# A change to a kernel

A Trainium2 kernel in Tile. Each change is traced through the code before it is run; then its result is given, and at the end why.

## The inputs

From the reference program:

~~~python
D_MODEL = 1024
BATCH = 1
SEQ = 1024
DEPTH = 2
D_MIX = D_MODEL
CONV_WIDTH = D_MIX // 4
CONV_GROUPS = 4
CONV_K = 31
MLA_HEADS = 8
MLA_NOPE = 64
MLA_ROPE = 32
MLA_QK = MLA_NOPE + MLA_ROPE
MLA_V = 64
MLA_WIDTH = MLA_HEADS * MLA_V
Q_LORA = 768
KV_LORA = 256
ROPE_THETA = 10000.0
Q_BLOCK = 128
SG_WIDTH = D_MIX - CONV_WIDTH - MLA_WIDTH
SG_HEADS = 4
SG_HEAD_DIM = SG_WIDTH // SG_HEADS
SG_CHUNK = 128
IN_SIZES = (CONV_WIDTH, CONV_WIDTH, CONV_WIDTH,
            Q_LORA, KV_LORA, MLA_ROPE, MLA_WIDTH,
            SG_WIDTH, SG_WIDTH, SG_WIDTH)
IN_COLS = 3 * CONV_WIDTH + Q_LORA + KV_LORA + MLA_ROPE + MLA_WIDTH + 3 * SG_WIDTH
EPS = 1e-6
kernel_name = 'hybrid_conv_mla_sgu_parallel_heads'
_drawn_inputs = setup_inputs
def setup_inputs(seed: int = 0) -> dict:
    key = jax.random.key(seed)
    ks = jax.random.split(key, 24)
    f32 = jnp.float32
    def nrm(k, shape, scale):
        return jax.random.normal(k, shape, f32) * scale
    def gain(k, shape):
        return 1.0 + 0.02 * jax.random.normal(k, shape, f32)
    L = DEPTH
    return {
        'x': jax.random.normal(ks[0], (BATCH, SEQ, D_MODEL), f32),
        'norm_g': gain(ks[1], (L, D_MODEL)),
        'w_in': nrm(ks[2], (L, D_MODEL, IN_COLS), D_MODEL ** -0.5),
        'conv_w': nrm(ks[3], (L, CONV_K, CONV_WIDTH), CONV_K ** -0.5),
        'conv_b': nrm(ks[4], (L, CONV_WIDTH), 0.01),
        'conv_ln_g': gain(ks[5], (L, CONV_WIDTH)),
        'conv_ln_b': nrm(ks[6], (L, CONV_WIDTH), 0.01),
        'conv_pw_w': nrm(ks[7], (L, CONV_WIDTH, CONV_WIDTH), CONV_WIDTH ** -0.5),
        'conv_pw_b': nrm(ks[8], (L, CONV_WIDTH), 0.01),
        'q_norm_g': gain(ks[9], (L, Q_LORA)),
        'w_uq': nrm(ks[10], (L, Q_LORA, MLA_HEADS * MLA_QK), Q_LORA ** -0.5),
        'kv_norm_g': gain(ks[11], (L, KV_LORA)),
        'w_ukv': nrm(ks[12], (L, KV_LORA, MLA_HEADS * (MLA_NOPE + MLA_V)), KV_LORA ** -0.5),
        'qk_q_g': gain(ks[13], (L, MLA_QK)),
        'qk_k_g': gain(ks[14], (L, MLA_QK)),
        'sg_ln_g': gain(ks[15], (L, SG_WIDTH)),
        'sg_ln_b': nrm(ks[16], (L, SG_WIDTH), 0.01),
        'sg_w': nrm(ks[17], (L, SG_HEADS, SG_CHUNK, SG_CHUNK), SG_CHUNK ** -0.5),
        'sg_b': 1.0 + nrm(ks[18], (L, SG_HEADS, SG_CHUNK), 0.1),
        'branch_norm_g': gain(ks[19], (L, D_MIX)),
        'w_out': nrm(ks[20], (L, D_MIX, D_MODEL), D_MIX ** -0.5),
    }
def setup_inputs(seed=0):
    import zlib
    import numpy as np
    out = dict(_drawn_inputs(seed))
    spreads = {}
    factors = {'conv_b': 5.094,
     'conv_ln_g': 4.318,
     'conv_ln_b': 8.0,
     'conv_pw_b': 5.572,
     'q_norm_g': 4.163,
     'qk_q_g': 4.172,
     'qk_k_g': 4.588,
     'sg_ln_g': 8.0,
     'sg_ln_b': 27.406,
     'branch_norm_g': 2.699}
    for name, (base, spread) in spreads.items():
        noise = np.random.default_rng([zlib.crc32(name.encode()), seed]).standard_normal(out[name].shape)
        drawn = base * np.exp(spread * noise) if base else spread * noise
        out[name] = __import__('jax').numpy.asarray(drawn.astype(out[name].dtype))
    for name, factor in factors.items():
        out[name] = (out[name] * factor).astype(out[name].dtype)
    return out
~~~

## The kernel

This version passes the check below. Parts that the changes do not touch are left out, as marked.

~~~python
import heapq
from contextlib import ExitStack
import numpy as np
import concourse.bass as bass
import concourse.tile as tile
from concourse import mybir
from concourse._compat import with_exitstack
F32 = mybir.dt.float32
F32R = mybir.dt.float32r
BF16 = mybir.dt.bfloat16
AF = mybir.ActivationFunctionType
ALU = mybir.AluOpType
AX = mybir.AxisListType
PSUM = bass.MemoryType.PSUM
DRAM = bass.MemoryType.DRAM
P = 128
S = 1024
D = 1024
NT = S // P
KC = D // P
L = 2
CW = 256
TAPS = 31
H = 8
NOPE = 64
ROPE = 32
DQK = NOPE + ROPE
DV = 64
MW = H * DV
QL = 768
KVL = 256
SW = 256
SH = 4
SD = SW // SH
EPS = 1e-6
MASKED = -1e30
C_A, C_GLU, C_ZC, C_CQ, C_CKV, C_KR, C_ZM, C_U, C_V, C_ZS = (
    0, 256, 512, 768, 1536, 1792, 1824, 2336, 2592, 2848)
UNITS = [
# ... lines 40 to 52 left out
PIECES = []
# ... lines 54 to 59 left out
PIECE_OFF = np.concatenate([[0], np.cumsum([k * n for _, k, n in PIECES])]).tolist()
W_TOT = PIECE_OFF[-1]
W_MAX = max(k * n for _, k, n in PIECES)
PC_CW, PC_CB, PC_LG, PC_LB, PC_SB, PC_QN, PC_KVN, PC_QG, PC_KG = (
    0, 62, 64, 66, 68, 72, 78, 80, 81)
PC_N = 82
PR_NG, PR_BG, PR_SLG, PR_SLB, PR_PB, PR_QR, PR_KR = (
    0, 1024, 2048, 2304, 2560, 2816, 2880)
PR_N = 2944
K_ID, K_MASK, K_CC, K_SS = 0, 128, 256, 512
K_N = 768
class Flow:
    def __init__(self):
        self.t = 0.0
        self.heap = []
        self.n = 0
        self.fill = []
        self.fill_t = 0.0
    def at(self, dt, fn):
        heapq.heappush(self.heap, (self.t + dt, self.n, fn))
        self.n += 1
    def step(self):
        while self.heap and self.heap[0][0] <= self.t:
            heapq.heappop(self.heap)[2]()
        while self.fill and self.fill_t <= self.t:
            dt, fn = self.fill.pop(0)
            self.fill_t += dt
            fn()
    def add_fill(self, dt, fns):
        if not self.fill:
            self.fill_t = max(self.fill_t, self.t)
        self.fill += [(dt, f) for f in fns]
    def drain(self):
        while self.heap or self.fill:
            if self.heap and (not self.fill or self.heap[0][0] <= self.fill_t):
                due, _, fn = heapq.heappop(self.heap)
                self.t = max(self.t, due)
                fn()
            else:
                self.t = max(self.t, self.fill_t)
                self.step()
@with_exitstack
def hybrid_trunk(ctx, tc, x, w, pc, pr, sgw, pww, cst, out):
    nc = tc.nc
    flow = Flow()
    def open_pool(name, side, bufs=1, **kw):
        cm = tc.tile_pool(name=name, bufs=bufs, side=side, reuse_waits="tile", **kw)
        return cm, cm.__enter__()
    def close_pool(cm):
        cm.__exit__(None, None, None)
    cp = ctx.enter_context(tc.tile_pool(name="cp", bufs=1, side="left"))
    wp = ctx.enter_context(tc.tile_pool(name="wp", bufs=1, side="left"))
    ps = ctx.enter_context(tc.tile_pool(name="ps", bufs=1, space=PSUM))
    dr = ctx.enter_context(tc.tile_pool(name="dr", bufs=1, space=DRAM))
    def bank(name):
        return ps.tile([P, 512], F32, tag="b1", bufs=4, name=name)
    def bank2(name):
        return ps.tile([P, 1024], F32, tag="b2", bufs=2, name=name)
    def mm(o, lhsT, rhs, start, stop):
        n, m = rhs.free_size(), lhsT.free_size()
        per = 4 if rhs.dtype == F32 else 1
        flow.t += max(per * n / 2400 + 0.0025, 0.107 * m / 128)
        nc.tensor.matmul(o, lhsT=lhsT, rhs=rhs, start=start, stop=stop)
    def mm3(o, lhs, rhs, start, stop):
        (lh, ll), (rh, rl) = lhs, rhs
        mm(o, lh, rh, start, False)
        mm(o, lh, rl, False, False)
        mm(o, ll, rh, False, stop)
    def tr(o, in_):
        flow.t += 0.109
        k = in_.shape[0]
        nc.tensor.transpose(out=o, in_=in_, identity=ident[:k, :k])
    def split(hi, lo, src):
        nc.scalar.copy(hi, src)
        nc.vector.tensor_tensor(out=lo, in0=src, in1=hi.bitcast(F32), op=ALU.subtract)
    def split_gain(hi, lo, src, gain):
        nc.scalar.activation(hi, src, AF.Identity, scale=gain)
        nc.vector.scalar_tensor_tensor(out=lo, in0=src, scalar=gain, in1=hi.bitcast(F32),
                                       op0=ALU.mult, op1=ALU.subtract)
    def rsqrt(out_, in_):
        nc.gpsimd.tensor_tensor(out=out_, in0=in_, in1=mhalf[:, :in_.shape[-1]], op=ALU.pow)
    def bc_mid(ap, n):
        return ap.unsqueeze(1).broadcast_to([ap.shape[0], n, ap.shape[-1]])
    def bc_last(ap, n):
        return ap.unsqueeze(2).broadcast_to([ap.shape[0], ap.shape[1], n])
    NP = len(PIECES)
    SLOTS, RAWS = 4, 2
    raws, parts = {}, {}
    def piece_dma(n):
        if n >= L * NP:
            return
        l, j = divmod(n, NP)
        _, k, nn = PIECES[j]
        sz = k * nn
        raws[n] = wp.tile([P, W_MAX], F32, tag="raw", bufs=RAWS, name=f"raw{n}")
        nc.sync.dma_start(raws[n][:, :sz], w[l, :, PIECE_OFF[j]:PIECE_OFF[j] + sz])
    def piece_split(n, eng=None, eng_hi=None):
        if n >= L * NP:
            return
        _, k, nn = PIECES[n % NP]
        sz = k * nn
        raw = raws.pop(n)
        wt = wp.tile([P, 2, W_MAX], F32R, tag="w", bufs=SLOTS, name=f"w{n}")
        if eng_hi:
            eng_hi.tensor_copy(wt[:, 0, :sz], raw[:, :sz])
        elif n % NP < 24:
            nc.scalar.copy(wt[:, 0, :sz], raw[:, :sz])
        else:
            nc.vector.tensor_copy(wt[:, 0, :sz], raw[:, :sz])
        (eng or nc.gpsimd).tensor_tensor(out=wt[:, 1, :sz], in0=raw[:, :sz],
                                         in1=wt[:, 0, :sz].bitcast(F32), op=ALU.subtract)
        parts[n] = [wt[:, s, :sz].rearrange("p (k n) -> p k n", n=nn) for s in (0, 1)]
        piece_dma(n + RAWS)
    WARM = 14
    VN_LAG = (18.0, 0.0)
    pending = []
    def next_split():
        if pending:
            n = pending.pop(0)
            name = PIECES[n % NP][0] if n < L * NP else ""
            fast = name in ("UQ0", "UQ1", "WO1", "V")
            piece_split(n, nc.vector if fast else None)
    def piece_done(n):
        pending.append(n + SLOTS)
        if PIECES[(n + SLOTS) % NP][0] != "WO0":
            flow.at(0.3, next_split)
    def late_splits():
        for n in list(pending):
            pending.pop(0)
            _, k, nn = PIECES[n % NP]
            sz = k * nn
            raw = raws.pop(n)
            wt = wp.tile([P, 2, W_MAX], F32R, tag="w", bufs=SLOTS, name=f"w{n}")
            nc.vector.tensor_copy(wt[:, 0, :sz], raw[:, :sz])
            yield
            for q in range(4):
# ... lines 196 to 198 left out
                if q == 3:
                    parts[n] = [wt[:, s, :sz].rearrange("p (k n) -> p k n", n=nn) for s in (0, 1)]
                    piece_dma(n + RAWS)
                yield
    class Unit:
        def __init__(self, l, name):
            js = [j for j, p_ in enumerate(PIECES) if p_[0] == name]
            self.base, self.kk, self.n = l * NP + js[0], PIECES[js[0]][1], len(js)
        def get(self, k):
            n = self.base + k // self.kk
            while n not in parts:
                next_split()
            hi, lo = parts[n]
            return hi[:, k % self.kk, :], lo[:, k % self.kk, :]
        def used(self, k, last):
            if last and (k + 1) % self.kk == 0:
                piece_done(self.base + k // self.kk)
    xmid = dr.tile([S, D], F32, name="xmid")
    yside = [dr.tile([S, CW + SW], F32, name=f"yside{l}") for l in range(L)]
    def layer_consts(l):
        pcs = cp.tile([P, PC_N], F32, tag="pcs", name=f"pcs{l}", bufs=2)
        nc.sync.dma_start(pcs, pc[l])
        rg = cp.tile([P, 128], F32, tag="rg", name=f"rg{l}")
        nc.sync.dma_start(rg, pr[l, PR_QR:PR_N].partition_broadcast(P))
        bgr = cp.tile([P, D], F32, tag="bgr", name=f"bgr{l}")
        nc.sync.dma_start(bgr, pr[l, PR_BG:PR_BG + D].partition_broadcast(P))
        dpc = cp.tile([P, 68], F32, tag="dpc", name=f"dpc{l}", bufs=2)
        nc.vector.tensor_scalar(dpc[:, 0:62], pcs[:, PC_CW:PC_CW + 62], 0.5, None, op0=ALU.mult)
        nc.vector.tensor_scalar(dpc[:, 62:66], pcs[:, PC_LG:PC_LG + 4], 0.5, None, op0=ALU.mult)
        nc.vector.tensor_tensor(out=dpc[:, 66:67], in0=pcs[:, PC_QG:PC_QG + 1],
                                in1=pcs[:, PC_KG:PC_KG + 1], op=ALU.mult)
        return pcs, rg, bgr, dpc
    def s0_load(l, i, pool):
        xt = pool.tile([P, D], F32, tag="xt", bufs=5, name=f"xt{l}_{i}")
        nc.sync.dma_start(xt, (x if l == 0 else xmid)[i * P:(i + 1) * P, :])
        return xt
    def s0_norm(l, i, xt, ng, pool, parts=1):
        jk = pool.tile([P, D], BF16, tag="s0jk", name="s0jk")
        st = pool.tile([P, 2], F32, tag="s0st", bufs=4, name=f"s0st{l}_{i}")
        nc.scalar.activation(jk, xt, AF.Square, accum_out=st[:, 0:1])
        nc.vector.tensor_scalar(st[:, 0:1], st[:, 0:1], 1.0 / D, EPS, op0=ALU.mult, op1=ALU.add)
        rsqrt(st[:, 1:2], st[:, 0:1])
        for q in range(parts):
            c = slice(q * D // parts, (q + 1) * D // parts)
            nc.vector.scalar_tensor_tensor(out=xt[:, c], in0=xt[:, c], scalar=st[:, 1:2],
                                           in1=ng[:, c], op0=ALU.mult, op1=ALU.mult)
        return xt
    def to_chan(src, dst, t0, name, halves=1):
        chan_of([src[:, k * P:(k + 1) * P] for k in range(KC)], dst, t0, name, halves)
    def chan_of(blocks, dst, t0, name, halves=1):
        n = KC // halves
        for k0 in range(0, KC, n):
            pt = bank2(name) if halves == 1 else bank(f"{name}_{k0}")
            for k in range(n):
                tr(pt[:, k * P:(k + 1) * P], blocks[k0 + k])
            split(dst[:, 0, k0:k0 + n, t0:t0 + P], dst[:, 1, k0:k0 + n, t0:t0 + P],
                  pt.rearrange("p (k t) -> p k t", t=P))
    ng = None
    h0_cm, h0p = open_pool("hT0_0", "left")
    hT = [h0p.tile([P, 2, KC, 512], F32R, name="hT0_0")]
    ng = h0p.tile([P, D], F32, name="ng")
    h1_cm, h1p = open_pool("hT1_0", "left")
    hT.append(h1p.tile([P, 2, KC, 512], F32R, name="hT1_0"))
    s_cm, sp = open_pool("S0", "right")
    a_cm, ap_ = open_pool("A0", "right")
    x_first = [s0_load(0, 0, sp)]
    nc.sync.dma_start(ng, pr[0, PR_NG:PR_NG + D].partition_broadcast(P))
    cst_sb = cp.tile([P, K_N], F32, name="cst_sb")
    nc.sync.dma_start(cst_sb[:, 0:256], cst[:, 0:256])
    piece_dma(0)
    piece_dma(1)
    x_first += [s0_load(0, i, sp) for i in range(1, 5)]
    mhalf = cp.tile([P, 64], F32, name="mhalf")
    nc.vector.memset(mhalf, -0.5)
    phalf = cp.tile([P, 8], F32, name="phalf")
    nc.vector.memset(phalf, 0.5)
    ones = cp.tile([P, 2], F32, name="ones")
# ... lines 276 to 279 left out
    zero_b = cp.tile([P, P], BF16, name="zero_b")
    nc.gpsimd.memset(zero_b, 0.0)
    warm = bank("warm")
    for _ in range(WARM):
        nc.tensor.matmul(warm.rearrange("p (a b) -> p a b", b=P), lhsT=zero_b,
                         rhs=bc_mid(zero_b, 4), start=True, stop=True)
    ident_b = cp.tile([P, P], BF16, name="ident_b")
    mask_b = cp.tile([P, P], BF16, name="mask_b")
    def late_consts():
        nc.sync.dma_start(cst_sb[:, 256:], cst[:, 256:])
        nc.vector.tensor_copy(ident_b, ident)
        nc.vector.tensor_copy(mask_b, cst_sb[:, K_MASK:K_MASK + P])
        return layer_consts(0)
    for l in range(L):
        last = l == L - 1
        if l > 0:
            h1_cm, h1p = open_pool(f"hT1_{l}", "left")
            hT.append(h1p.tile([P, 2, KC, 512], F32R, name=f"hT1_{l}"))
            a_cm, ap_ = open_pool(f"A{l}", "right")
        def hsel(i):
            t = hT[i // 4]
            t0 = (i % 4) * P
            return lambda k: (t[:, 0, k, t0:t0 + P], t[:, 1, k, t0:t0 + P])
        def tok(o, un, i, n, final):
            flow.step()
            hk = hsel(i)
            for k in range(KC):
                (hh, _), (wh, wl) = hk(k), un.get(k)
                mm(o, hh, wh[:, :n], k == 0, False)
                mm(o, hh, wl[:, :n], False, False)
            for k in range(KC):
                mm(o, hk(k)[1], un.get(k)[0][:, :n], False, k == KC - 1)
                un.used(k, final)
        def tok_pairs(name, done, before=None):
            un = Unit(l, name)
            for p in range(4):
                o = None
                for t in (0, 1):
                    if before:
                        before(2 * p + t)
                    o = o if t else bank(f"{name}_{l}_{p}")
                    tok(o[:, t * 256:(t + 1) * 256], un, 2 * p + t, 256, p == 3 and t == 1)
                done(p, o)
        def chan(un, c0, half, final, name):
            flow.step()
            o = bank(name)
            t = hT[half]
            for k in range(KC):
                wh, wl = un.get(k)
                mm3(o, (wh[:, c0:c0 + P], wl[:, c0:c0 + P]), (t[:, 0, k, :], t[:, 1, k, :]),
                    k == 0, k == KC - 1)
                un.used(k, final)
            return o
        pair = lambda o: o.rearrange("p (t c) -> p t c", c=256)
        vn = [ap_.tile([P, NT, SW], F32R, tag="vnzc", name=f"vn{l}")]
        ug = ap_.tile([P, NT, SW], F32, name=f"ug{l}")
        rows = ap_.tile([P, 3, 256], F32, name=f"rows{l}")
        slg, slb, pwb = (rows[:, n, :] for n in range(3))
        sgm = ap_.tile([P, SH, P], F32, name=f"sgm{l}")
        pwt = ap_.tile([P, 2, CW], F32, name=f"pwt{l}")
        def layer_norm_stats(srcs, mv, rstd):
            for t, s_ in enumerate(srcs):
                b6 = ap_.tile([P, 6], F32, tag="b6", bufs=4, name="b6")
                nc.vector.bn_stats(b6, s_)
                nc.vector.bn_aggr(mv[:, t, :], b6)
            nc.vector.tensor_scalar(rstd, mv[:, :, 1], EPS, None, op0=ALU.add)
            rsqrt(rstd, rstd)
        def v_done(p, o):
            vg = ap_.tile([P, 2, SW], F32, tag="e2k", bufs=5, name=f"vg{l}_{p}")
            nc.scalar.activation(vg, pair(o), AF.Gelu_apprx_tanh)
            def rest():
                mv = ap_.tile([P, 2, 2], F32, tag="mv", bufs=4, name="mv")
                rstd = ap_.tile([P, 2], F32, tag="rstd", bufs=4, name="rstd")
                layer_norm_stats([vg[:, 0, :], vg[:, 1, :]], mv, rstd)
                for t in (0, 1):
                    nc.vector.tensor_scalar(vg[:, t, :], vg[:, t, :], mv[:, t, 0:1],
                                            rstd[:, t:t + 1], op0=ALU.subtract, op1=ALU.mult)
                flow.at(VN_LAG[l], gains)
            def gains():
                nc.gpsimd.tensor_tensor(out=vg, in0=vg, in1=bc_mid(slg, 2), op=ALU.mult)
                nc.gpsimd.tensor_tensor(out=vg, in0=vg, in1=bc_mid(slb, 2), op=ALU.add)
                if p % 2 == 0:
                    vn.append(sp.tile([P, NT // 2, SW], F32R, tag="xt", bufs=5, name=f"vl{l}_{p}"))
                hi, lo = vn[0][:, 2 * p:2 * p + 2, :], vn[-1][:, p % 2 * 2:p % 2 * 2 + 2, :]
                nc.scalar.copy(hi, vg)
                nc.gpsimd.tensor_tensor(out=lo, in0=vg, in1=hi.bitcast(F32), op=ALU.subtract)
            flow.at(0.8, rest)
        def rows_load():
            nc.sync.dma_start(rows, pr[l, PR_SLG:PR_QR].rearrange("(n c) -> n c", c=256)
                              .partition_broadcast(P))
            nc.sync.dma_start(sgm, sgw[l])
            nc.sync.dma_start(pwt, pww[l])
        if l == 0:
            xts = dict(enumerate(x_first))
            hs0 = {0: s0_norm(0, 0, xts.pop(0), ng, sp, 2)}
            piece_split(0, eng_hi=nc.vector)
            to_chan(hs0.pop(0), hT[0], 0, "pth0_0", 2)
            piece_split(1, nc.vector)
            hs0[1] = s0_norm(0, 1, xts.pop(1), ng, sp)
            consts = []
            def before(i):
                if i + 1 < NT:
                    to_chan(hs0.pop(i + 1), hT[(i + 1) // 4], (i + 1) % 4 * P, f"pth0_{i + 1}")
                for j in ([2] if i == 0 else [3, 4] if i == 1 else [i + 3]):
                    if j < NT:
                        hs0[j] = s0_norm(0, j, xts.pop(j), ng, sp)
                if i + 5 < NT:
                    xts[i + 5] = s0_load(0, i + 5, sp)
                if i == 1:
                    piece_split(2)
                if i == 3:
                    rows_load()
                    consts.append(late_consts())
                    piece_split(3)
            tok_pairs("V", v_done, before)
            cs = consts[0]
        else:
            rows_load()
            def s0_rest(i):
                to_chan(hs1[i], hT[1], i % 4 * P, f"pth{l}_{i}")
            def s0_last():
                xt = s0_load(l, 7, sp)
                def norm():
                    hs1[7] = s0_norm(l, 7, xt, ng, sp)
                    flow.at(2.5, lambda: s0_rest(7))
                flow.at(2.5, norm)
            s0_last()
            for i in range(4, 7):
                flow.at(1.0 + 1.5 * (i - 4), lambda i=i: s0_rest(i))
            tok_pairs("V", v_done)
        pcs, rg, bgr, dpc = cs
        qrg, krg = rg[:, 0:64], rg[:, 64:128]
        accs = []
        for ct in (0, 1):
            yp = ap_.tile([P, TAPS - 1 + S], F32, tag="yp", bufs=2, name=f"yp{l}_{ct}")
            nc.gpsimd.memset(yp[:, :TAPS - 1], 0.0)
            un = Unit(l, f"A{ct}")
            for half in (0, 1):
                g_ps = chan(un, 128, half, False, f"glu{l}_{ct}{half}")
                tg = ap_.tile([P, 512], F32, tag="e2k", bufs=5, name="tg")
                nc.scalar.activation(tg, g_ps, AF.Tanh, scale=0.5)
                a_ps = chan(un, 0, half, half == 1, f"a{l}_{ct}{half}")
                c0 = TAPS - 1 + half * 512
                nc.vector.scalar_tensor_tensor(out=yp[:, c0:c0 + 512], in0=tg, scalar=1.0, in1=a_ps,
                                               op0=ALU.add, op1=ALU.mult)
            acc = ap_.tile([P, S], F32, tag="acc", bufs=2, name=f"acc{l}_{ct}")
            accs.append(acc)
            def tap(j, ct=ct, yp=yp, acc=acc):
                wc = dpc[:, ct * TAPS + j:ct * TAPS + j + 1]
                if j == 0:
                    nc.vector.tensor_scalar(acc, yp[:, 0:S], wc, pcs[:, PC_CB + ct:PC_CB + ct + 1],
                                            op0=ALU.mult, op1=ALU.add)
                else:
                    nc.vector.scalar_tensor_tensor(out=acc, in0=yp[:, j:j + S], scalar=wc, in1=acc,
                                                   op0=ALU.mult, op1=ALU.add)
            flow.add_fill(1.45, [lambda j=j, f=tap: f(j) for j in range(TAPS)])
        nc.gpsimd.affine_select(out=sgm, in_=sgm, pattern=[[0, SH], [1, P]],
                                compare_op=ALU.is_ge, fill=0.0, base=0, channel_multiplier=-1)
        sgs = sp.tile([P, 2, SH, P], F32R, tag="xt", bufs=5, name=f"sgs{l}")
        nc.scalar.copy(sgs[:, 0], sgm)
        nc.gpsimd.tensor_tensor(out=sgs[:, 1], in0=sgm, in1=sgs[:, 0].bitcast(F32), op=ALU.subtract)
        def u_done(p, o):
            nc.scalar.activation(ug[:, 2 * p:2 * p + 2, :], pair(o), AF.Gelu_apprx_tanh)
        tok_pairs("U", u_done)
        def mix(g):
            o = bank(f"mix{l}_{g}")
            o3 = o.rearrange("p (c d) -> p c d", d=SD)
            gc = slice(g * SD, (g + 1) * SD)
            mm(o3, sgs[:, 0, g, :], vn[0][:, :, gc], True, False)
            for q in (0, 1):
                mm(o3[:, q * 4:q * 4 + 4, :], sgs[:, 0, g, :], vn[1 + q][:, :, gc], False, False)
            mm(o3, sgs[:, 1, g, :], vn[0][:, :, gc], False, True)
            nc.vector.scalar_tensor_tensor(out=ug[:, :, gc], in0=o3,
                                           scalar=pcs[:, PC_SB + g:PC_SB + g + 1],
                                           in1=ug[:, :, gc], op0=ALU.add, op1=ALU.mult)
        def silu2(o, dst, shape):
            t = ap_.tile(shape, F32, tag="e2k", bufs=5, name="tz")
            nc.scalar.activation(t, o, AF.Tanh, scale=0.5)
            nc.vector.scalar_tensor_tensor(out=dst, in0=t, scalar=1.0, in1=o,
                                           op0=ALU.add, op1=ALU.mult)
        def branch_out(y, i0, c0):
            st = ap_.tile([P, 4], F32, tag="bst", bufs=4, name="bst")
            jk = ap_.tile([P, 256], F32, tag="jk", bufs=1, name="jk")
            for t in (0, 1):
                nc.scalar.activation(jk, y[:, t, :], AF.Square, accum_out=st[:, t:t + 1])
            def rest():
                nc.vector.tensor_scalar(st[:, 0:2], st[:, 0:2], 1.0 / 256, 4.0 * EPS,
                                        op0=ALU.mult, op1=ALU.add)
                rsqrt(st[:, 2:4], st[:, 0:2])
                g0 = 0 if c0 == 0 else CW + MW
                for t in (0, 1):
                    nc.vector.scalar_tensor_tensor(
                        out=y[:, t, :], in0=y[:, t, :], scalar=st[:, 2 + t:3 + t],
                        in1=bgr[:, g0:g0 + 256], op0=ALU.mult, op1=ALU.mult)
                dst = yside[l][i0 * P:(i0 + 2) * P, c0:c0 + 256].rearrange("(t p) c -> p t c", p=P)
                flow.at(1.5, lambda: nc.sync.dma_start(dst, y))
            flow.at(1.0, rest)
        def zs_done(p, o):
            zz = ap_.tile([P, 512], F32, tag="e2k", bufs=5, name="zz")
            silu2(o, zz, [P, 512])
            u = ug[:, 2 * p:2 * p + 2, :]
            nc.gpsimd.tensor_tensor(out=u, in0=u, in1=pair(zz), op=ALU.mult)
            flow.at(3.0, lambda: branch_out(u, 2 * p, CW))
        def zs_before(i):
            if i in (0, 1):
                mix(2 * i)
                mix(2 * i + 1)
        tok_pairs("ZS", zs_done, zs_before)
        zc = ap_.tile([P, NT, CW], F32, tag="vnzc", name=f"zc{l}")
        def zc_done(p, o):
            silu2(o, zc[:, 2 * p:2 * p + 2, :].rearrange("p t c -> p (t c)"), [P, 512])
        tok_pairs("ZC", zc_done)
        def conv_norm(p):
# ... lines 493 to 497 left out
            mv = ap_.tile([P, 2, 2], F32, tag="mv", bufs=4, name="mvc")
            rstd = ap_.tile([P, 2], F32, tag="rstd", bufs=4, name="rstdc")
            layer_norm_stats([o[:, :256], o[:, 256:]], mv, rstd)
            nt = ap_.tile([P, 2, CW], F32, tag="nt", bufs=1, name="nt")
            for t in (0, 1):
                nc.vector.tensor_scalar(nt[:, t, :], o[:, t * 256:(t + 1) * 256], mv[:, t, 0:1],
                                        rstd[:, t:t + 1], op0=ALU.subtract, op1=ALU.mult)
            flow.at(4.5, lambda: conv_swish(p, nt))
        def conv_swish(p, nt):
            b = bank(f"cb{l}_{p}")
# ... lines 508 to 510 left out
            sT = ap_.tile([P, 2, 256], F32, tag="sT", bufs=1, name="sT")
            th = ap_.tile([P, 2, 256], F32, tag="th", bufs=1, name="th")
# ... lines 513 to 519 left out
            nc.vector.scalar_tensor_tensor(out=sT, in0=th, scalar=1.0, in1=sT,
                                           op0=ALU.add, op1=ALU.mult)
            if not pws:
                pws.append(parts_of(pwt, "pws", nc.gpsimd))
            ss = parts_of(sT, f"ss{p}", nc.vector)
            flow.at(4.0, lambda: conv_point(p, ss))
        pws = []
        def parts_of(a, name, eng):
            t = sp.tile([P, 2, 2, 256], F32R, tag="xt", bufs=5, name=f"{name}_{l}")
            nc.scalar.copy(t[:, 0], a)
            eng.tensor_tensor(out=t[:, 1], in0=a, in1=t[:, 0].bitcast(F32), op=ALU.subtract)
            return t
        def conv_point(p, ss):
            y = bank(f"cy{l}_{p}")
            pw = pws[0]
            for t in (0, 1):
                for ct in (0, 1):
                    mm3(y[:, t * 256:(t + 1) * 256], [ss[:, a, ct, t * P:(t + 1) * P] for a in (0, 1)],
                        (pw[:, 0, ct, :], pw[:, 1, ct, :]), ct == 0, ct == 1)
            yc = ap_.tile([P, 2, CW], F32, tag="yc", bufs=2, name="yc")
            nc.vector.scalar_tensor_tensor(out=yc, in0=pair(y), scalar=0.5, in1=bc_mid(pwb, 2),
                                           op0=ALU.mult, op1=ALU.add)
            nc.gpsimd.tensor_tensor(out=yc, in0=yc, in1=zc[:, 2 * p:2 * p + 2, :], op=ALU.mult)
            flow.at(2.5, lambda: branch_out(yc, 2 * p, 0))
        flow.add_fill(5.5, [lambda p=p: conv_norm(p) for p in range(4)])
        zsm = cp.tile([P, NT, MW], F32, tag="zsm", name=f"zsm{l}")
        kr = cp.tile([P, NT, ROPE], F32, tag="kr", name=f"kr{l}")
        def zm_done(p, o):
            silu2(pair(o), zsm[:, 2 * p:2 * p + 2, 0:256], [P, 2, 256])
# ... lines 549 to 559 left out
        cqT = cpool.tile([P, 2, 6, S], F32R, name=f"cqT{l}")
        ms = cp.tile([P, 2, NT], F32, tag="ms", name=f"ms{l}")
        def latent(o, dst, c, half, gcol, first, acc):
            tk = slice(half * 512, (half + 1) * 512)
            split_gain(dst[:, 0, c, tk], dst[:, 1, c, tk], o, gcol)
            if first:
                nc.scalar.activation(acc, o, AF.Square)
            else:
                sq = cpool.tile([P, 512], F32, tag="sq", bufs=2, name="sq")
                nc.scalar.activation(sq, o, AF.Square)
                nc.gpsimd.tensor_tensor(out=acc, in0=acc, in1=sq, op=ALU.add)
        def mean_sq(which, half, acc, n):
            o = bank(f"ms{l}_{which}{half}")
            for t in range(4):
                mm(o[:, 2 * t:2 * t + 1], acc[:, t * P:(t + 1) * P], ones[:, 0:1], True, True)
            src = o[:, 0:8].rearrange("p (t two) -> p t two", two=2)[:, :, 0]
            nc.vector.tensor_scalar(ms[:, which, half * 4:half * 4 + 4], src, 1.0 / n, EPS,
                                    op0=ALU.mult, op1=ALU.add)
        c2_cm, c2pool = open_pool(f"C2_{l}", "right")
        ckvT = c2pool.tile([P, 2, 2, S], F32R, name=f"ckvT{l}")
        tabs = [cpool.tile([P, NT, ROPE], F32, name=f"tab{n}_{l}") for n in (0, 1)]
        krs = cpool.tile([P, NT, ROPE], F32, name=f"krs{l}")
        krot = cpool.tile([P, NT, ROPE], F32, name=f"krot{l}")
        rkv = cpool.tile([P, NT], F32, name=f"rkv{l}")
        skv = cpool.tile([P, NT], F32, name=f"skv{l}")
        qeps = cpool.tile([P, NT], F32, name=f"qeps{l}")
        keps = cpool.tile([P, NT], F32, name=f"keps{l}")
        def tables(gg):
            nc.gpsimd.tensor_tensor(out=tabs[0], in0=cc, in1=bc_mid(gg[:, 0:32], NT), op=ALU.mult)
            nc.gpsimd.tensor_tensor(out=tabs[1], in0=ss_, in1=bc_mid(gg[:, 32:64], NT), op=ALU.mult)
        def key_prep():
            tables(krg)
            nc.scalar.activation(krs, kr, AF.Square)
            nc.vector.tensor_reduce(out=keps, in_=krs, axis=AX.X, op=ALU.add)
            nc.vector.tensor_scalar(keps, keps, DQK * EPS, None, op0=ALU.add)
            nc.gpsimd.tensor_tensor(out=krot, in0=kr, in1=tabs[0], op=ALU.mult)
            for a, b in ((0, 16), (16, 0)):
                nc.gpsimd.tensor_tensor(out=krs[:, :, a:a + 16], in0=kr[:, :, b:b + 16],
                                        in1=tabs[1][:, :, a:a + 16], op=ALU.mult)
            nc.gpsimd.tensor_tensor(out=krot, in0=krot, in1=krs, op=ALU.add)
            tables(qrg)
        def kv_scales():
            rsqrt(rkv, ms[:, 0, :])
            nc.gpsimd.tensor_tensor(out=skv, in0=ms[:, 0, :], in1=phalf, op=ALU.pow)
            nc.vector.tensor_tensor(out=keps, in0=keps, in1=ms[:, 0, :], op=ALU.mult)
        flow.at(3.0, key_prep)
        un = Unit(l, "CKV")
        for half in (0, 1):
            acc = c2pool.tile([P, 512], F32, tag="sqa", bufs=2, name="sqkv")
# ... lines 609 to 614 left out
        for u in range(3):
            un = Unit(l, f"CQ{u}")
            for half in (0, 1):
                for c in (0, 1):
                    o = chan(un, c * P, half, half == 1 and c == 1, f"cq{l}_{u}{c}{half}")
                    if sqq is None:
                        sqq = [c2pool.tile([P, 512], F32, tag="sqa", bufs=2, name=f"sqq{n}")
# ... lines 622 to 630 left out
        ksb = qp.tile([P, NT, H, DQK], F32, name=f"ksb{l}")
        vsb = qp.tile([P, NT, MW], F32, name=f"vsb{l}")
        qsb = qp.tile([P, NT, H, DQK], F32, name=f"qsb{l}")
        def key_out(i, kps):
            sq = cpool.tile([P, 512], F32, tag="sq", bufs=2, name="sqk")
# ... lines 636 to 639 left out
            kst = cpool.tile([P, 2, H], F32, tag="kst", bufs=3, name="kst")
# ... lines 641 to 644 left out
            def scale():
                nc.vector.tensor_tensor(out=kn, in0=kn, in1=bc_last(kst[:, 0, :], NOPE),
                                        op=ALU.mult)
                nc.vector.tensor_scalar(kst[:, 1, :], kst[:, 0, :], skv[:, i:i + 1], None,
                                        op0=ALU.mult)
                nc.vector.tensor_tensor(out=ksb[:, i, :, NOPE:DQK], in0=bc_mid(krot[:, i, :], H),
                                        in1=bc_last(kst[:, 1, :], ROPE), op=ALU.mult)
# ... lines 652 to 669 left out
        def query_out(u, i, o):
            hs = slice(4 * u, 4 * u + 4)
            o3 = o[:, :384].rearrange("p (h d) -> p h d", d=DQK)
            sq = cpool.tile([P, 512], F32, tag="sq", bufs=2, name="sqq_")
# ... lines 674 to 676 left out
            qs = cpool.tile([P, 4], F32, tag="qs", bufs=3, name="qs")
# ... lines 678 to 681 left out
            t2 = cpool.tile([P, 4, ROPE], F32, tag="t2", bufs=2, name="t2")
            def scale():
                nc.vector.tensor_tensor(out=qsb[:, i, hs, :], in0=qsb[:, i, hs, :],
                                        in1=bc_last(qs, DQK), op=ALU.mult)
                for a, b in ((0, 16), (16, 0)):
                    nc.gpsimd.tensor_tensor(out=t2[:, :, a:a + 16], in0=qr[:, :, b:b + 16],
                                            in1=bc_mid(tabs[1][:, i, a:a + 16], 4), op=ALU.mult)
                flow.at(1.0, rot)
            def rot():
                nc.vector.tensor_tensor(out=qr, in0=qr, in1=bc_mid(tabs[0][:, i, :], 4), op=ALU.mult)
                nc.vector.tensor_tensor(out=qr, in0=qr, in1=t2, op=ALU.add)
            flow.at(2.3, scale)
        uq = [Unit(l, "UQ0"), Unit(l, "UQ1")]
        def query(u, i):
            tk = slice(i * P, (i + 1) * P)
            flow.step()
            o = bank(f"qps{l}_{u}{i}")
            for k in range(6):
                mm3(o[:, :384], (cqT[:, 0, k, tk], cqT[:, 1, k, tk]), uq[u].get(k), k == 0, k == 5)
                uq[u].used(k, i == NT - 1)
            query_out(u, i, o)
# ... lines 703 to 709 left out
        def side_load(i, conv, sgu):
            tk = slice(i * P, (i + 1) * P)
            nc.sync.dma_start(conv, yside[l][tk, 0:CW])
            nc.sync.dma_start(sgu, yside[l][tk, CW:])
        def mla_norm(i, ym, pool):
            st = pool.tile([P, 2], F32, tag="yst", bufs=4, name="yst")
            nc.scalar.activation(ym, zsm[:, i, :], AF.Square, accum_out=st[:, 0:1])
            nc.vector.tensor_scalar(st[:, 0:1], st[:, 0:1], 1.0 / MW, 4.0 * EPS,
                                    op0=ALU.mult, op1=ALU.add)
            rsqrt(st[:, 1:2], st[:, 0:1])
            nc.vector.scalar_tensor_tensor(out=ym, in0=zsm[:, i, :], scalar=st[:, 1:2],
                                           in1=bgr[:, CW:CW + MW], op0=ALU.mult, op1=ALU.mult)
        def early_load(i):
            sd = t1p.tile([P, 512], F32, tag="qkraw", bufs=2, name="yse")
            side_load(i, sd[:, 0:CW], sd[:, CW:])
            early_src[i] = [sd]
        def early_norm(i):
            ym = t1p.tile([P, 512], F32, tag=("p03", "os")[i], bufs=(1, 2)[i], name="yme")
            mla_norm(i, ym, t1p)
            early_src[i].append(ym)
        def open_t():
            flow.drain()
            close_pool(c_cm)
            cm, tp = open_pool(f"T{l}", "right")
            t_cm.append(cm)
            return tp
        attention(nc, flow, t1p, open_t, late_splits, [lambda i=i: query(1, i) for i in range(2, NT)],
                  bank, bank2, mm, mm3, tr, split, ident_b, mask_b,
                  ksb, qsb, vsb, zsm, dpc[:DQK, 66:67], (early_load, early_norm), l)
        close_pool(t_cm[0])
        if not last:
            ncs = layer_consts(l + 1)
            s_cm, sp = open_pool(f"S{l + 1}", "right")
        ya_cm, yp_ = open_pool(f"Ya{l}", "right")
        yT, yns = {}, {}
        def y_load(i):
            yn = yns[i] = yp_.tile([P, D], F32, tag="yn", bufs=3, name="yn")
            side_load(i, yn[:, 0:CW], yn[:, CW + MW:])
        def y_norm(i):
            mla_norm(i, yns[i][:, CW:CW + MW], yp_)
        def y_tile(i, pool):
            yT[i] = pool.tile([P, 2, KC, P], F32R, name=f"yT{l}_{i}")
            return yT[i]
        def y_out(un, c, i, final):
            o = bank(f"po{l}_{c}_{i}")
            part = lambda a, k: yT[i][:, a, k, :]
            if final:
                for k in range(KC):
                    mm3(o, (part(0, k), part(1, k)), un.get(k), k == 0, k == KC - 1)
                    un.used(k, True)
            else:
                for k in range(KC):
                    for b in (0, 1):
                        mm(o, part(0, k), un.get(k)[b], k == 0 and b == 0, False)
                for k in range(KC):
                    mm(o, part(1, k), un.get(k)[0], False, k == KC - 1)
            y_add(o, c, i)
        def y_add(o, c, i):
            xr = xrs.pop((c, i))
            nc.vector.tensor_tensor(out=xr, in0=o, in1=xr, op=ALU.add)
            nc.sync.dma_start((out if last else xmid)[i * P:(i + 1) * P, c * 512:(c + 1) * 512], xr)
        xrs = {}
        def x_load(c, i):
            xr = xrs[c, i] = yp_.tile([P, 512], F32, tag="xr", bufs=3, name="xr")
            nc.sync.dma_start(xr, (x if l == 0 else xmid)[i * P:(i + 1) * P, c * 512:(c + 1) * 512])
        seq = [(c, i) for c in (0, 1) for i in range(NT)]
        for i in (0, 1):
            sd, ym = early_src.pop(i)
            blk = lambda t, k: t[:, k * P:(k + 1) * P]
            chan_of([blk(sd, 0), blk(sd, 1)] + [blk(ym, k) for k in range(4)] + [blk(sd, 2), blk(sd, 3)],
                    y_tile(i, yp_), 0, f"pty{l}_{i}")
            y_load(i + 2)
            y_norm(i + 2)
# ... lines 783 to 786 left out
        yb_cm, ybp = open_pool(f"Yb{l}", "right")
        if not last:
            h0_cm, h0p = open_pool(f"hT0_{l + 1}", "left")
            nhT = [h0p.tile([P, 2, KC, 512], F32R, name=f"hT0_{l + 1}")]
            ng = h0p.tile([P, D], F32, name=f"ng{l + 1}")
            nc.sync.dma_start(ng, pr[l + 1, PR_NG:PR_NG + D].partition_broadcast(P))
        def s0_next(j):
            xt = s0_load(l + 1, j, sp)
            def norm():
                h = hs1[j] = s0_norm(l + 1, j, xt, ng, sp)
                if j < 4:
                    flow.at(3.5, lambda: to_chan(h, nhT[0], j * P, f"pth{l + 1}_{j}"))
            flow.at(2.5, norm)
        hs1 = {}
        units = [Unit(l, "WO0"), Unit(l, "WO1")]
        for n, (c, i) in enumerate(seq):
            if n + 4 < NT:
                y_norm(n + 4)
            if n + 5 < NT:
                y_load(n + 5)
            if n + 2 < NT:
                to_chan(yns.pop(n + 2), y_tile(n + 2, ybp), 0, f"pty{l}_{n + 2}")
            if n + 2 < len(seq):
                x_load(*seq[n + 2])
            flow.step()
            y_out(units[c], c, i, i == NT - 1)
            if not last and c == 1 and i < 7:
                flow.at(2.0, lambda i=i: s0_next(i))
        flow.drain()
        close_pool(yb_cm)
        close_pool(ya_cm)
        if not last:
            hT, cs = nhT, ncs
def attention(nc, flow, t1p, open_t, late_splits, extra, bank, bank2, mm, mm3, tr, split, ident_b, mask_b,
              ksb, qsb, vsb, zsm, kgain, early, l):
    heads, probs, outs, vhs = {}, {}, {}, {}
    busy = {"act": flow.t, "dve": flow.t}
    LAG = 0.1
    SL_K, SL_S, SL_T, SL_P = 0.0, 0.0, 0.0, 0.0
    QKPOS = (2, 0, 7, 6, 5)
    SORD = (0, 1, 2, 3, 7, 6, 5, 4)
    PRIO = (0, 2, 1)
    WPOS = (1, 3, 6, 4)
    splits = None
    pool = {"t1": t1p}
    def est(eng, dur, ready):
        busy[eng] = max(busy[eng], ready + LAG) + dur
        return busy[eng]
# ... lines 835 to 837 left out
    def v_split(h):
        vh = vhs[h] = pool["t"].tile([P, NT, 2, DV], F32R, tag="vh", bufs=2, name=f"vh{l}_{h}")
        hc = vsb[:, :, h * DV:(h + 1) * DV]
        nc.vector.tensor_copy(vh[:, :, 0, :], hc)
        est("dve", 0.35, flow.t)
        nc.gpsimd.tensor_tensor(out=vh[:, :, 1, :], in0=hc, in1=vh[:, :, 0, :].bitcast(F32),
                                op=ALU.subtract)
    def qk_part(h, which, half):
        p_ = pool["t"] if h % 2 else t1p
        if h not in heads:
            heads[h] = [p_.tile([P, 2, S], F32R, tag=t, name=f"{t}{l}_{h}") for t in ("qT", "kT")]
        o = bank(f"qkt{l}_{h}{which}{half}")
        src, dst = (qsb, heads[h][0]) if which == "q" else (ksb, heads[h][1])
        for t in range(4):
            tr(o[:DQK, t * P:(t + 1) * P], src[:, half * 4 + t, h, :])
        tk = slice(half * 512, (half + 1) * 512)
        hi, lo = dst[:DQK, 0, tk], dst[:DQK, 1, tk]
        raw = t1p.tile([P, 512], F32, tag="qkraw", bufs=2, name="qkraw")[:DQK, :]
        if which == "q":
            nc.scalar.copy(raw, o[:DQK, :])
        else:
            nc.scalar.activation(raw, o[:DQK, :], AF.Identity, scale=kgain)
        nc.vector.tensor_copy(hi, raw)
        nc.gpsimd.tensor_tensor(out=lo, in0=raw, in1=hi.bitcast(F32), op=ALU.subtract)
        f = est("act", 0.55, flow.t)
        b1_free.remove(min(b1_free))
        b1_free.append(f)
        t_ready[h, which, half] = est("dve", 0.35, f) + (1.5 if h else 5.0)
    def score(h, i):
        qT, kT = heads[h]
        tk = slice(i * P, (i + 1) * P)
        n = (i + 1) * P
        nb = 1 if i < 4 else 2
        wd = n // nb
        o = bank2(f"s{l}_{h}_{i}")
# ... lines 873 to 877 left out
        src = o.rearrange("p (b n) -> p b n", n=512)[:, :nb, :wd]
        st = probs.setdefault((h, i // 4), {})
        if "sum" not in st:
            st["sum"] = t1p.tile([P, 3, 4], F32, tag="rsum", bufs=4, name=f"rs{l}_{h}_{i}")
        sm = st["sum"]
        t = i % 4
        nc.vector.tensor_reduce(out=sm[:, 1, t:t + 1], in_=src if nb > 1 else o[:, :wd],
                                axis=AX.XY if nb > 1 else AX.X, op=ALU.max, negate=True)
        if i < 4:
            pr_ = t1p.tile([P, n], F32, tag=f"p0{i}", name=f"p{l}_{h}_{i}")
        else:
            pr_ = pool["t"].tile([P, S], F32, tag="p1", bufs=4, name=f"p{l}_{h}_{i}")
        nc.scalar.activation(pr_[:, :n].rearrange("p (b n) -> p b n", b=nb), src, AF.Exp,
                             bias=sm[:, 1, t:t + 1], accum_out=sm[:, 0, t:t + 1])
        st[t] = pr_
# ... lines 893 to 897 left out
    def ptrans(h, half, j):
        st = probs[h, half]
# ... lines 900 to 910 left out
        pT = pool["t"].tile([P, 2, 512], F32R, tag="pT", bufs=3, name=f"pT{l}_{h}{half}{j}")
# ... lines 912 to 918 left out
    def pv(h, half, j, pT, tk):
# ... lines 920 to 930 left out
        os_ = t1p.tile([DV, 512], F32, tag="os", bufs=2, name="os")
# ... lines 932 to 934 left out
    def finish(h, half, os_):
        b = bank(f"ot{l}_{h}{half}")
        for t in range(4):
            tr(b[:, t * DV:(t + 1) * DV], os_[:, t * P:(t + 1) * P])
        z = zsm[:, half * 4:half * 4 + 4, h * DV:(h + 1) * DV]
        nc.vector.tensor_tensor(out=z, in0=b[:, 0:4 * DV].rearrange("p (t d) -> p t d", d=DV), in1=z,
                                op=ALU.mult)
        f = est("dve", 0.35, flow.t)
        b1_free.remove(min(b1_free))
        b1_free.append(f)
# ... lines 945 to 986 left out
    def t_when():
        if "t" not in pool or not tq or n_pt >= 3:
            return None
        h, half, j = tq[0]
        off = max(0, j - 4 * half)
        if any((h, 4 * half + t) not in s_ready for t in range(off, 4)):
            return None
        if any(k not in s_ready for k in [(h, 4 * half + t) for t in range(4)]):
            return None
        return max([s_ready[h, 4 * half + t] for t in range(off, 4)] + [min(b1_free), min(pt_free)]) + SL_T
    def p_when():
        return pq[0][0] + SL_P if pq else None
# ... lines 999 to 1011 left out
        flow.t = max(flow.t, when)
# ... lines 1013 to 1057 left out
    def chunks(a):
        return a.reshape(L, -1, P, a.shape[-1]).transpose(0, 2, 1, 3)
    parts = []
    for _, cols in UNITS:
# ... lines 1062 to 1070 left out
    def col(a):
        return a.reshape(L, -1, P).transpose(0, 2, 1)
# ... lines 1073 to 1081 left out
    def swap(g):
        r = g[:, NOPE:]
        return [r, r[:, ROPE // 2:], r[:, :ROPE // 2]]
# ... lines 1085 to 1096 left out
        np.eye(P, dtype=np.float32), np.where(ki <= qi, 0.0, MASKED).astype(np.float32),
# ... lines 1098 to 1100 left out
_INS = ["x", "w", "pc", "pr", "sgw", "pww", "cst"]
def kernel(**inputs):
# ... lines 1103 to 1108 left out
    for name in _INS:
        a = np.ascontiguousarray(packed[name])
        arrays[f"in_{name}_dram"] = a
        args.append(nc.dram_tensor(f"in_{name}_dram", a.shape, mybir.dt.from_np(a.dtype),
                                   kind="ExternalInput").ap())
    args.append(nc.dram_tensor("out_0_dram", (S, D), F32, kind="ExternalOutput").ap())
# ... lines 1115 to 1119 left out
~~~

## The check

Each version is built for the chip and then run in the instruction-level simulator with its race detector on. The run must end, and the outputs must be finite and agree with the reference within bounds. A version can fail by a data race, a semaphore race, a deadlock, NaN or inf, wrong values, a read of memory that it has not written, or a refusal by the build. The simulator fills memory that was never written with NaN and refuses most reads of bytes that still belong to an earlier tile. Tile gives a tile its slot at its first write; tiles of one tag take their slots in the order in which the code first writes them, while other ready work may be reordered; a deadlock over slots is found when the kernel is built.

## Change 1, to the kernel above

~~~diff
--- before.py
+++ after.py
@@ -177,7 +177,7 @@
         if pending:
             n = pending.pop(0)
             name = PIECES[n % NP][0] if n < L * NP else ""
-            fast = name in ("UQ0", "UQ1", "WO1", "V")
+            fast = name in ("UQ0", "UQ1") or (name == "WO1" and n % 2 == 0)
             piece_split(n, nc.vector if fast else None)
     def piece_done(n):
         pending.append(n + SLOTS)
@@ -228,11 +228,14 @@
         nc.vector.tensor_tensor(out=dpc[:, 66:67], in0=pcs[:, PC_QG:PC_QG + 1],
                                 in1=pcs[:, PC_KG:PC_KG + 1], op=ALU.mult)
         return pcs, rg, bgr, dpc
+    def s0_tile(l, i, pool, name="xt"):
+        return pool.tile([P, D], F32, tag="xt", bufs=5, name=f"{name}{l}_{i}")
     def s0_load(l, i, pool):
-        xt = pool.tile([P, D], F32, tag="xt", bufs=5, name=f"xt{l}_{i}")
-        nc.sync.dma_start(xt, (x if l == 0 else xmid)[i * P:(i + 1) * P, :])
+        xt = s0_tile(l, i, pool)
+        nc.sync.dma_start(xt, x[i * P:(i + 1) * P, :])
         return xt
-    def s0_norm(l, i, xt, ng, pool, parts=1):
+    def s0_norm(l, i, xt, ng, pool, parts=1, dst=None):
+        dst = xt if dst is None else dst
         jk = pool.tile([P, D], BF16, tag="s0jk", name="s0jk")
         st = pool.tile([P, 2], F32, tag="s0st", bufs=4, name=f"s0st{l}_{i}")
         nc.scalar.activation(jk, xt, AF.Square, accum_out=st[:, 0:1])
@@ -240,9 +243,9 @@
         rsqrt(st[:, 1:2], st[:, 0:1])
         for q in range(parts):
             c = slice(q * D // parts, (q + 1) * D // parts)
-            nc.vector.scalar_tensor_tensor(out=xt[:, c], in0=xt[:, c], scalar=st[:, 1:2],
+            nc.vector.scalar_tensor_tensor(out=dst[:, c], in0=xt[:, c], scalar=st[:, 1:2],
                                            in1=ng[:, c], op0=ALU.mult, op1=ALU.mult)
-        return xt
+        return dst
     def to_chan(src, dst, t0, name, halves=1):
         chan_of([src[:, k * P:(k + 1) * P] for k in range(KC)], dst, t0, name, halves)
     def chan_of(blocks, dst, t0, name, halves=1):
@@ -397,14 +400,7 @@
             rows_load()
             def s0_rest(i):
                 to_chan(hs1[i], hT[1], i % 4 * P, f"pth{l}_{i}")
-            def s0_last():
-                xt = s0_load(l, 7, sp)
-                def norm():
-                    hs1[7] = s0_norm(l, 7, xt, ng, sp)
-                    flow.at(2.5, lambda: s0_rest(7))
-                flow.at(2.5, norm)
-            s0_last()
-            for i in range(4, 7):
+            for i in range(4, 8):
                 flow.at(1.0 + 1.5 * (i - 4), lambda i=i: s0_rest(i))
             tok_pairs("V", v_done)
         pcs, rg, bgr, dpc = cs
@@ -770,7 +766,12 @@
             nc.sync.dma_start((out if last else xmid)[i * P:(i + 1) * P, c * 512:(c + 1) * 512], xr)
         xrs = {}
         def x_load(c, i):
-            xr = xrs[c, i] = yp_.tile([P, 512], F32, tag="xr", bufs=3, name="xr")
+            if c == 1 and not last:
+                xt = xts[i] = s0_tile(l + 1, i, sp)
+                nc.sync.dma_start(xt[:, 0:512], xmid[i * P:(i + 1) * P, 0:512])
+                xr = xrs[c, i] = xt[:, 512:]
+            else:
+                xr = xrs[c, i] = yp_.tile([P, 512], F32, tag="xr", bufs=3, name="xr")
             nc.sync.dma_start(xr, (x if l == 0 else xmid)[i * P:(i + 1) * P, c * 512:(c + 1) * 512])
         seq = [(c, i) for c in (0, 1) for i in range(NT)]
         for i in (0, 1):
@@ -790,13 +791,11 @@
             nhT = [h0p.tile([P, 2, KC, 512], F32R, name=f"hT0_{l + 1}")]
             ng = h0p.tile([P, D], F32, name=f"ng{l + 1}")
             nc.sync.dma_start(ng, pr[l + 1, PR_NG:PR_NG + D].partition_broadcast(P))
+        xts = {}
         def s0_next(j):
-            xt = s0_load(l + 1, j, sp)
-            def norm():
-                h = hs1[j] = s0_norm(l + 1, j, xt, ng, sp)
-                if j < 4:
-                    flow.at(3.5, lambda: to_chan(h, nhT[0], j * P, f"pth{l + 1}_{j}"))
-            flow.at(2.5, norm)
+            h = hs1[j] = s0_norm(l + 1, j, xts.pop(j), ng, sp, dst=s0_tile(l + 1, j, sp, "h"))
+            if j < 4:
+                flow.at(3.5, lambda: to_chan(h, nhT[0], j * P, f"pth{l + 1}_{j}"))
         hs1 = {}
         units = [Unit(l, "WO0"), Unit(l, "WO1")]
         for n, (c, i) in enumerate(seq):
@@ -810,8 +809,8 @@
                 x_load(*seq[n + 2])
             flow.step()
             y_out(units[c], c, i, i == NT - 1)
-            if not last and c == 1 and i < 7:
-                flow.at(2.0, lambda i=i: s0_next(i))
+            if not last and c == 1:
+                flow.at(1.5, lambda i=i: s0_next(i))
         flow.drain()
         close_pool(yb_cm)
         close_pool(ya_cm)
~~~

### Trace

1. The hunks, in the diff's order.
 - `next_split`: `fast` drops "V" and keeps "WO1" only for even `n`. This picks the engine (VectorE or GpSimd) of the low-part subtract; tags "raw" and "w" are unchanged.
 - `s0_tile` is new: a `[P, D]` F32 tile of tag "xt", `bufs=5`. `s0_load` now always reads `x`.
 - `s0_norm` gains `dst`; the `scalar_tensor_tensor` writes `dst[:, c]` and returns `dst`.
 - Layer 1 start: `s0_last` is removed; `s0_rest` is scheduled for 4 to 7.
 - `x_load`: for `c == 1` in layer 0, an "xt" tile of `sp` is taken; its left half is loaded from `xmid`, and its right half is the residual `xr`.
 - `s0_next`: no load; it norms `xts.pop(j)` into a fresh "xt" tile named "h".
 - Loop: `s0_next(i)` is queued for all eight `i`, at 1.5 instead of 2.0.

2. `fast`. Is the GpSimd path legal for a V piece? The operation is `tensor_tensor(out=wt[:, 1, :sz], in0=raw..., in1=wt[:, 0...])`, all three operands in SBUF, since `raw` and `wt` come from `wp`. GpSimd is barred from PSUM, and it already runs this same subtract for other pieces, such as A0. The order against the high-part copy is a tile dependency. This closes.

3. `s0_load` reading `x` only. Which callers remain? `x_first` and `before` both pass `l = 0`; the layer 1 callers, `s0_last` and the old `s0_next`, are gone. The source is right.

4. Name `xts`. In layer 0, `before` uses `xts = dict(...)`, popping until `hs0[7]`. The later `xts = {}` rebinds the same variable of `hybrid_trunk`, after `tok_pairs("V", v_done, before)` has been traced. `x_load` reaches `xts` only for `c == 1`, first at loop index n = 6, after `xts = {}`. A few lines before the loop are left out; the printed loop starts its loads with `x_load(*seq[n + 2])`, so the omitted ones would naturally cover seq[0] and seq[1], both c = 0. No unbound name is seen.

5. Data in the merged tile. For row block i, `xt[:, 0:512]` is loaded from `xmid[..., 0:512]`, written by `y_add` at n = i; the load is traced at n = 6 + i, six trips later, and `xmid` is a tile of `dr`, so Tile orders the read after the write. The right half is loaded from `x` columns 512 to 1023, then `y_add` puts `o + xr` in place at n = 8 + i. `s0_next(i)` is queued after that, so all 1024 columns are the layer's output. Values agree with the old reload through `xmid`.

6. Slots of "xt" in the new pool `S1`. It is opened by `open_pool(f"S{l + 1}", "right")`, with five slots. Does anything take the tag before the loop reaches c = 1? `layer_consts` uses `cp`; `y_load` and the c = 0 residuals use `yp_`. So the count starts at zero at n = 6.

7. The order of first writes by hand. `seq[n + 2]` gives (1, 0) at n = 6.
 - n = 6: xt1_0 is written by its DMA (slot 1).
 - n = 7: xt1_1 (slot 2).
 - n = 8: xt1_2 (slot 3); then `y_out(1, 0)`; then `flow.at(1.5, s0_next(0))` with due time T + 1.5, where T is `flow.t` after that `y_out`.
 - n = 9: `x_load(1, 3)` writes xt1_3 (slot 4). Then `flow.step()`.

8. Does that step at n = 9 already run `s0_next(0)`? `flow.t` moves only in `mm`, `tr` and `drain` here. At n = 9 the guards `n + 4 < NT`, `n + 5 < NT` and `n + 2 < NT` are all false, so no `to_chan` runs, and `flow.t` is still T. The heap test is `self.heap[0][0] <= self.t`, that is T + 1.5 <= T, which is false. `y_out` itself has no `flow.step`. So `s0_next(0)` does not run at n = 9.

9. n = 10: `y_out(1, 1)` at n = 9 has added 24 matmuls; at 512 columns that is 24 × 0.2158 = 5.18, past 1.5. But in the body `x_load(*seq[12])`, that is (1, 4), stands before `flow.step()`. So xt1_4 is written first and takes slot 5. Then the step runs `s0_next(0)`, which asks for `s0_tile(..., "h")`: h1_0, sixth in the tag. The split at n = 10 holds whatever the piece width is, since no earlier step can be late enough.

10. Which tile can leave for h1_0? Its first write is `scalar_tensor_tensor(out=dst[:, c], in0=xt[:, c], ...)` with `xt` = xt1_0. A tile's release depends on all its accessors, and this same instruction reads xt1_0, so slot 1 is freed only after it has run. The instruction therefore waits for a slot that it alone can free, unless another slot becomes free.

11. Could slots 2 to 5 come free first? xt1_1 is last read by the norm in `s0_next(1)`, whose output is h1_1. That is a later tile of the same tag, and tiles of one tag are first written in code order, so h1_1 cannot pass h1_0. xt1_2, xt1_3 and xt1_4 are in the same position with h1_2 to h1_4. xt1_5, traced at n = 11, queues behind h1_0 as well. No slot opens.

12. Was this cycle present before? There the norm was in place (`out=xt[:, c]`), so a tile was one slot from load to transpose, with no second tile asked for while the first was held. The first layer still uses `dst=None` and keeps that form; only the `dst=` call in `s0_next` closes the loop.

13. Remaining places. `s0_rest(4..7)` reads `hs1[4..7]`: `flow.drain()` after the loop runs the last `s0_next`, so the keys exist when tracing. The partial residual `xr = xt[:, 512:]` is an ordinary SBUF operand. Neither produces an earlier failure in tracing; the slot cycle appears when the schedule is made.

14. Weighing. The data path, names and engine choices hold. The slot cycle of steps 7 to 11 does not depend on timing on the chip: five xt tiles fill five slots, and the sixth tile's first write needs a reader of the first to finish, which is that very write. The forecast is a deadlock over the "xt" slots, found while the kernel is built.

Verdict before the run: it deadlocks (chance of passing: 3 in 100).

### Result

The version deadlocked.

~~~text
DeadlockException: Deadlock detected!
Tile h1_0_6172 (needed by I-6178, InstTensorScalarPtr from kernel.py::246) is waiting for a slot of tag 'xt' of pool 'S1' (bufs=5); all of that tag's slots are held by xt1_0_6029, xt1_1_6059, xt1_2_6089, xt1_3_6139, xt1_4_6169.
Tile s0st1_4_6352 (needed by I-6353, InstActivation from kernel.py::241) is waiting for a slot of tag 's0st' of pool 'S1' (bufs=4); all of that tag's slots are held by s0st1_0_6174, s0st1_1_6211, s0st1_2_6259, s0st1_3_6307.
Tile w42_6780 (needed by I-6781, InstTensorCopy from kernel.py::166) is waiting for a slot of tag 'w' of pool 'wp' (bufs=4); all of that tag's slots are held by w38_6436, w39_6441, w40_6446, w41_6451.
Tile raw44_6783 (needed by I-6784, InstDMACopy from kernel.py::155) is waiting for a slot of tag 'raw' of pool 'wp' (bufs=2); all of that tag's slots are held by raw42_6449, raw43_6454.
If the tiles on a line above must be live at the same time, raise bufs= for their tag or give some of them another tag.
  line 1114, in kernel: with tile.TileContext(nc, schedule_with_timeline_sim=True) as tc:
~~~

## Trying a fix

Steps 9 to 11 found it: h1_0 waits on 'xt' of S1 (bufs=5), held by xt1_0 to xt1_4, and its write frees xt1_0. A repair must write h1_0 before xt1_4; stepping the flow before x_load does so and keeps the separate destination.

~~~diff
--- before.py
+++ after.py
@@ -806,7 +806,7 @@
             if n + 2 < NT:
                 to_chan(yns.pop(n + 2), y_tile(n + 2, ybp), 0, f"pty{l}_{n + 2}")
+            flow.step()
             if n + 2 < len(seq):
                 x_load(*seq[n + 2])
-            flow.step()
             y_out(units[c], c, i, i == NT - 1)
             if not last and c == 1:
~~~

At n = 10 the order becomes xt1_0 to xt1_3, h1_0, xt1_4, then h1_1, xt1_5 and so on. Each tile now needs releases only by earlier norms, or by to_chan of h1_0 to h1_3; h1_7 is written while at most xt1_7 and h1_4 to h1_6 are held. No space is added. The risk is tightness: all five slots stay in use, so a late transpose or a hidden fault in layer 1 could still show. Chance of passing: 86 in 100.

The patched version passed the check.

The run confirms the reorder, on the simulator only and not on a chip. It cures the fault and keeps every part of the change, but due work is now traced ahead of the same trip's load in both layers. "A repair must write h1_0 before xt1_4" is too strong: norming in place, as step 12 shows, also removes the cycle. No other printed place shows the slip.

## Why change 1 failed

The deciding rule is Tile's: a slot comes free only after every accessor of its tile, and tiles of one tag are first written in code order. Before the change the norm wrote in place (`out=xt[:, c]`), so no instruction held one "xt" slot while asking for another. The separate `dst` took that protection away, and with the load traced ahead of the step, five `xt` tiles were first written before the first output; the patched version keeps `dst` and passes.

On a chip. The build stops while the instructions are being ordered, so no program exists and nothing reaches a chip.

The trace in hindsight. The forecast of a deadlock was right, and steps 7 to 11 decided it. The patched version changes only where `flow.step()` stands and passes, which bears out step 9's reading of that order.

Step 4 guessed at the left-out lines ("would naturally cover seq[0] and seq[1]"). The result does not show them, but the build reached scheduling, so no unbound name stopped the tracing. The values argued in step 5 could not be tested while the build stopped; the patched version ran and agreed with the reference within bounds.

To carry over. When an in-place operation is given a separate output tile of the same tag, count the tiles of that tag that are first written before the output and still held when it asks for its slot. If they fill `bufs`, and each can be released only by the operation itself or by work that must wait for the output's first write, the build deadlocks.
